# A change to a kernel

A Trainium2 kernel in raw Bass. Each change is traced through the code before it is run; then its result is given, and at the end why.

## The inputs

From the reference program:

~~~python
D_MODEL = 1024
BATCH = 1
SEQ = 512
DEPTH = 2
N_MIXERS = 2
RMS_EPS = 1e-6
LN_EPS = 1e-5
CHUNK = 128
A_WIDTH = 2 * D_MODEL
A_GROUPS = 8
A_GROUP_DIM = A_WIDTH // A_GROUPS
B_WIDTH = 3 * D_MODEL // 2
B_HEADS = 12
B_HEAD_DIM = B_WIDTH // B_HEADS
CONV_WIDTH = 4
RG_C = 8.0
N_A_LAYERS = (DEPTH + 1) // 2
N_B_LAYERS = DEPTH // 2
DEPTH_2 = 1
N_MEM = 256
EPS = 1e-6
FOX_HEADS = 8
FOX_HEAD_DIM = 64
FOX_WIDTH = FOX_HEADS * FOX_HEAD_DIM
Q_BLOCK = 128
GDN_HEADS = 4
GDN_HEAD_DIM = 128
GDN_WIDTH = GDN_HEADS * GDN_HEAD_DIM
CHUNK_2 = 64
MIX_WIDTH = FOX_WIDTH + GDN_WIDTH
IN_PROJ_SIZES = (FOX_WIDTH, FOX_WIDTH, FOX_WIDTH, FOX_HEADS,
                 GDN_WIDTH, GDN_WIDTH, GDN_WIDTH, GDN_WIDTH, GDN_HEADS, GDN_HEADS)
IN_PROJ_WIDTH = sum(IN_PROJ_SIZES)
SPLIT_POINTS = tuple(np.cumsum(IN_PROJ_SIZES)[:-1].tolist())
MEM_HEADS = 4
MEM_HEAD_DIM = D_MODEL // MEM_HEADS
D_FF = 2816
FFN_RESIDUAL_WEIGHT = 0.5
_drawn_inputs = setup_inputs
def setup_inputs(seed=0):
    out = dict(first_inputs(seed))
    for name, value in second_inputs(seed + 1).items():
        if name != "x":
            out[name + "_2"] = value
    return out
def setup_inputs(seed=0):
    import zlib
    import numpy as np
    out = dict(_drawn_inputs(seed))
    spreads = {}
    factors = {'a_ln_w': 3.056,
     'a_ln_b': 7.842,
     'b_gate_a_b': 8.0,
     'b_gate_x_b': 8.0,
     'ffn1_pre_norm_2': 3.209,
     'ffn1_post_norm_2': 4.552,
     'gdn_out_norm_2': 5.106,
     'mix_post_norm_2': 4.205,
     'mem_pre_norm_2': 4.91,
     'mem_kv_norm_2': 3.409,
     'mem_post_norm_2': 17.773,
     'ffn2_pre_norm_2': 87.209,
     'ffn2_post_norm_2': 158.943}
    for name, (base, spread) in spreads.items():
        noise = np.random.default_rng([zlib.crc32(name.encode()), seed]).standard_normal(out[name].shape)
        drawn = base * np.exp(spread * noise) if base else spread * noise
        out[name] = __import__('jax').numpy.asarray(drawn.astype(out[name].dtype))
    for name, factor in factors.items():
        out[name] = (out[name] * factor).astype(out[name].dtype)
    return out
~~~

## The kernel

This version passes the check below. Parts that the changes do not touch are left out, as marked.

~~~python
from contextlib import ExitStack
import numpy as np
import concourse.bass as bass
from concourse import mybir
F32 = mybir.dt.float32
F32R = mybir.dt.float32r
I32 = mybir.dt.int32
ALU = mybir.AluOpType
ACT = mybir.ActivationFunctionType
AX = mybir.AxisListType
P = 128
SEQ = 512
TOK = SEQ // P
D = 1024
KD = D // P
# ... lines 16 to 19 left out
KB = BW // P
FF = 2816
KF = FF // P
FOXH, FOXD = 8, 64
# ... lines 24 to 26 left out
MEM = 256
KM = MEM // P
MH, MHD = 4, 256
RMS_EPS = 1e-6
# ... lines 31 to 33 left out
SLOT = (0, 6, 12, 17)
# ... lines 35 to 42 left out
VEC = {}
# ... lines 44 to 50 left out
        self.name, self.rounds, self.tiles = name, rounds, tiles
# ... lines 52 to 55 left out
PHASES = [
# ... lines 57 to 63 left out
PH = {ph.name: ph for ph in PHASES}
def number(phases):
    base = 0
    for ph in phases:
# ... lines 68 to 87 stand in the diff
        eng.sem_inc(passed, 1)
def _members(kind, *parts):
    return [(f"{name}_{kind}", n) for name, n in parts]
STATS = ("s0", 1), ("s1", 1), ("s2", 1), ("s2b", 1), ("m", 1), ("f1", 1), ("s3", 1), ("mx", 1), ("s4", 1), ("mo", 1), ("s5", 1), ("f2", 1)
SPLITS = ("s0", KD), ("s1", KD), ("s2", KD), ("m", KD), ("s3", KD), ("m2", KD), ("s4", KD), ("s5", KD)
SQUARES = ("s0", KD), ("s1", KD), ("s2", 2 * KD), ("m", KD), ("s3", KD), ("s4", KD), ("s5", KD)
# ... lines 94 to 100 stand in the diff
    *(_members(kind, *FFNS) for kind in ("tg", "tu", "y", "yh", "yl")),
    _members("sg", *FFNS[1:]), _members("neg", ("lam", 1), ("rows", 1)), _members("exp", ("lam", 1), ("rows", 1)),
    *(_members(kind, ("gl", 2 * GH), ("go", GH)) for kind in ("sq", "sums", "diags", "spread", "scaled")),
    *([(f"b_{b}", n * KB), (f"g_{g}", n * 3 * GH)] for b, g, n in (("xb", "xb", 1), ("xc0", "c0", 1), ("taps", "taps", 2), ("xc", "conv", 1))),
    *(_members(kind, ("fx", FOXH * TOK), ("ma", MH * TOK)) for kind in ("s", "nm", "e", "p", "t", "pt")),
# ... lines 106 to 109 left out
class Sems:
    def __init__(self, nc, ctx):
        self.nc, self.ctx, self.made, self.key, self.start = nc, ctx, {}, {}, {}
        for members in SHARED:
            total = 0
# ... lines 115 to 122 left out
    def due(self, name, value):
        return self(name), value + self.start.get(name, 0)
class Chain:
    def __init__(self, eng, sem):
        self.eng, self.sem, self.at, self.n = eng, sem, 0, 0
    def __call__(self, instruction):
        instruction.then_inc(self.sem, 1)
        self.at = self.at + 1
# ... lines 131 to 134 left out
def build(nc, dram, out, phases=PHASES, dump=None):
# ... lines 136 to 138 left out
    with ctx:
# ... lines 140 to 142 left out
        X = place("residual", 0, [KD, SEQ])
        XH = place("x_hi", 16, [KD, SEQ], F32R)
        XL = place("x_lo", 32, [KD, SEQ], F32R)
        F = place("branch_out", 32, [KD, SEQ])
        YAT = 48
        RAW = place("raw_weights", 144, [2, RMAX, P])
        WH = place("weights_hi", 166, [RMAX, P], F32R)
        WL = place("weights_lo", 177, [RMAX, P], F32R)
        T = place("temps", 188, [7, SEQ])
        RB = place("rms_rows", 202, [SEQ])
        IDENT = place("ident", 204, [P])
        ONES = place("ones", 204.5, [P])
        V_ = place("vecs", 205, [NVEC])
        SM = place("small_cols", 206.5, [64])
        SC = place("scratch_cols", 206.75, [128])
        assert NVEC * 4 <= 1536
        def vec(name, k=0):
            return V_[:, bass.ds(VEC[name] + k, 1)] if not isinstance(k, int) else V_[:, VEC[name] + k:VEC[name] + k + 1]
        PS = [ctx.enter_context(nc.psum_tensor(f"bank{i}", [P, SEQ], F32))[:, :] for i in range(8)]
        S = Sems(nc, ctx)
        due = S.due
        units_ready, units_used = S("units_ready"), S("units_used")
        def wait(eng, sem, value):
            wait_alone(eng, sem, value, S("scalar_passed") if eng is nc.scalar else S("gpsimd_passed"))
        A_X = place("a_x", YAT, [KD, SEQ])
# ... lines 168 to 184 left out
        def sp_loads(sp):
            for ph in phases:
                src = dram[ph.name]
                def body(r, parity, pair, ph=ph, src=src):
                    if isinstance(r, int) and ph.base + r == 0:
                        at = 0
                        for j, n in enumerate(ph.units):
                            sp.dma_start(RAW[:, 0, at:at + n, :].rearrange("p t n -> p (t n)"), src[0][:, at * P:(at + n) * P]).then_inc(S(f"raw_first{j}"), 16)
                            at += n
                        return
                    if not (isinstance(r, int) and ph.base + r < 2):
                        sp.wait_ge(units_ready, 4 * (ph.base - 1) + 4 * r)
                    sp.dma_start(RAW[:, parity, 0:ph.tiles, :].rearrange("p t n -> p (t n)"), src[r]).then_inc(S(f"raw{parity}"), 16)
                rounds(sp, ph, body)
        def split_unit(pool, ph, r, j, parity):
            n, at = ph.units[j], sum(ph.units[:j])
# ... lines 201 to 226 left out
                def body(r, parity, pair, ph=ph, after_first=after_first):
                    very_first = isinstance(r, int) and ph.base + r == 0
                    if not very_first:
                        loaded(pool, ph, parity, pair)
                    for j in range(4):
                        if very_first:
                            pool.wait_ge(*due(f"raw_first{j}", 16))
                        split_unit(pool, ph, r, j, parity)
                    if first(r) and after_first:
                        after_first()
                rounds(pool, ph, body)
        def feature_tile(pe, ph, r, js, ps, xh, xl, ready=None):
            k, last_k = 0, sum(ph.units[j] for j in js) - 1
            for j in js:
                pe.wait_ge(units_ready, ph.used(r, j))
                for t in range(ph.units[j]):
                    if ready:
                        ready(k)
                    wh, wl = WH[:, SLOT[j] + t, :], WL[:, SLOT[j] + t, :]
# ... lines 246 to 250 left out
        def tile_pair(pe, ph, banks, xh, xl, ready):
            for k in range(KD):
                ready(k)
                for i in range(2):
# ... lines 255 to 257 left out
                    wh, wl = WH[:, SLOT[j] + t, :], WL[:, SLOT[j] + t, :]
# ... lines 259 to 264 left out
        def token_tiles(pe, ph, r, parity, banks, xh, xl, ready=None, free=None):
            for j in range(4):
# ... lines 267 to 270 left out
                wh = WH[:, SLOT[j]:SLOT[j] + 4, :].rearrange("p t n -> p (t n)")
                wl = WL[:, SLOT[j]:SLOT[j] + 4, :].rearrange("p t n -> p (t n)")
# ... lines 273 to 283 left out
        def pe_sum(pe, name, acc, ps, count=KD, ntok=TOK):
# ... lines 285 to 288 left out
        def pe_spread(pe, name, diag, ps, n=SEQ):
            pe.wait_ge(*due(f"{name}_diag", 1))
            nc.tensor.matmul(ps[:, 0:n], ONES[:, :], diag, start=True, stop=True).then_inc(S(f"{name}_rows"), 1)
        def inverse_root(step, out_, x, scratch):
            y, z, w = scratch
# ... lines 294 to 310 stand in the diff
                col.unsqueeze(2).to_broadcast([P, n, P]), ALU.mult).then_inc(S(f"{name}_diag"), 1)
        def act_split(act, name, k, parity, src, gain, ready, sq_scales=(None,)):
            ready()
            n = len(sq_scales)
            nc.scalar.activation(XH[:, k, :], src, ACT.Copy, scale=gain).then_inc(S(f"{name}_hi"), 1)
            for q, sc in enumerate(sq_scales):
                if not (isinstance(k, int) and k < 2):
                    wait(act, *due(f"{name}_added", (k - 1) * n))
                kw = {} if sc is None else {"scale": sc}
                nc.scalar.activation(T[:, 2 * q + parity, :], src, ACT.Square, **kw).then_inc(S(f"{name}_sq"), 1)
        def dve_split(dve, name, k, parity, src, gain, accs):
            dve.wait_ge(*due(f"{name}_hi", k + 1))
            nc.vector.scalar_tensor_tensor(out=XL[:, k, :], in0=src, scalar=gain, in1=XH[:, k, :].bitcast(F32), op0=ALU.mult, op1=ALU.subtract).then_inc(S(f"{name}_lo"), 1)
            n = len(accs)
# ... lines 325 to 335 stand in the diff
            nc.scalar.activation(dst, ps[:, 0:n], ACT.Copy).then_inc(S(f"{name}_rb"), 1)
        PV, PU, PO = PH["a_v"], PH["a_ug"], PH["a_out"]
        COL = SM[:, 0:4]
        MV = SM[:, 8:16].rearrange("p (t c) -> p t c", c=2)
        RSTD = SM[:, 16:20]
        def act_setup(act):
            for i in range(4):
                act.dma_start(A_X[:, 2 * i:2 * i + 2, :], dram["x"][:, 2 * i:2 * i + 2, :]).then_inc(S(f"x_in{i}"), 16)
# ... lines 344 to 348 left out
            for k in range(KD):
                act_split(act, "s0", k, k % 2, A_X[:, k, :], vec("norm0", k), lambda: wait(act, *due(f"x_in{k // 2}", 16)))
        def dve_setup(dve, step):
            nc.vector.memset(ONES[:, :], 1.0).then_inc(S("ones"), 1)
# ... lines 353 to 362 stand in the diff
            nc.gpsimd.affine_select(out=IDENT[:, :], in_=IDENT[:, :], compare_op=ALU.not_equal, fill=1.0, base=0,
                                    pattern=[[-1, P]], channel_multiplier=1).then_inc(S("ident"), 1)
# ... lines 365 to 384 left out
            def body(r, parity, pair):
                if parity:
                    if isinstance(r, int):
                        wait(act, *due("s0_diag", 1))
                    wait(act, units_used, PV.used(r, 3))
                    for i in range(TOK):
                        nc.scalar.activation(A_V[:, i, bass.ds(pair * SEQ, SEQ)], PS[i], ACT.Gelu_apprx_tanh, scale=COL[:, i:i + 1]).then_inc(S("a_v_free"), 1)
                    if isinstance(r, int):
                        act_rows(act, "s0", PS[6], RB[:, :])
# ... lines 394 to 396 left out
            def body(r, parity, pair):
                if parity:
                    for i in range(TOK):
                        dve.wait_ge(*due("a_v_free", pair * 4 + (i + 1)))
                        step(nc.vector.bn_stats(BN[:, i, pair, :], A_V[:, i, bass.ds(pair * SEQ, SEQ)]))
# ... lines 402 to 430 left out
            def body(r, parity, pair):
                wait(act, *due("a_tu", r + 1))
                nc.scalar.activation(T[:, 3, :], T[:, 0, :], ACT.Gelu_apprx_tanh).then_inc(S("a_gu"), 1)
                wait(act, *due("a_tg", r + 1))
                nc.scalar.activation(T[:, 4, :], T[:, 1, :], ACT.Tanh, scale=0.5).then_inc(S("a_th"), 1)
                wait(act, *due("a_y", r + 1))
                nc.scalar.activation(A_YH[:, r, :], T[:, 5, :], ACT.Copy).then_inc(S("a_yh"), 1)
# ... lines 438 to 469 left out
            def body(r, parity, pair):
                bank_free(pe, "a_x", r)
                feature_tile(pe, PO, r, range(4), PS[parity], A_YH, A_YL,
                             (lambda k: pe.wait_ge(*due("a_yl", k + 1))) if first(r) else None)
            rounds(pe, PO, body)
        def act_a_out(act):
            wait(act, *due("a_yl", KA))
            act.dma_start(X[:, :, :], dram["x"]).then_inc(S("x_again"), 16)
            rounds(act, PO, lambda r, parity, pair: act_split(
                act, "s1", r, parity, X[:, r, :], vec("norm1", r), lambda: wait(act, *due("a_x", r + 1))))
        def dve_a_out(dve, step):
            dve.wait_ge(*due("x_again", 16))
# ... lines 482 to 489 stand in the diff
        NG = SM[:, 24:32]
        def log1p_exp_neg_abs(dve, step, name, out_, x, e, s2):
# ... lines 492 to 518 left out
            nc.vector.tensor_tensor(NG, V_[:, VEC["normf"]:VEC["normf"] + KD], V_[:, VEC["ffn1_pre"]:VEC["ffn1_pre"] + KD], ALU.mult).then_inc(S("lru_cols"), 1)
# ... lines 520 to 552 left out
        def act_b_in(act):
# ... lines 554 to 579 left out
            def body(r, parity, pair):
# ... lines 581 to 584 left out
                nc.scalar.activation(B_XC[:, parity, :], B_XB[:, parity, XB0:XB0 + SEQ], ACT.Identity,
                                     scale=V_[:, bass.ds(VEC["conv"] + 3 * KB + r, 1)], bias=V_[:, bass.ds(VEC["conv_b"] + r, 1)]).then_inc(S("b_xc0"), 1)
# ... lines 587 to 596 left out
            round_y(last - 1)
            gate_activations(last, 1)
# ... lines 599 to 606 stand in the diff
            def conv(r, parity):
                dve.wait_ge(*due("b_xc0", r + 1))
# ... lines 609 to 670 left out
        def pe_b_out(pe):
            def products(bank, j, ts):
                for t in ts:
                    k = 3 * j + t
                    pe.wait_ge(*due("b_yl", k + 1))
                    wh, wl = WH[:, SLOT[j] + t, :], WL[:, SLOT[j] + t, :]
# ... lines 677 to 699 left out
        def act_b_out(act):
            rounds(act, PBO, lambda r, parity, pair: act_split(
                act, "s2", r, parity, X[:, r, :], NG[:, bass.ds(r, 1)], lambda: wait(act, *due("b_x", r + 1)),
                (None, vec("normf", r))))
        def dve_b_out(dve, step):
            def body(r, parity, pair):
# ... lines 706 to 713 stand in the diff
                if first(r):
                    pe.wait_ge(*due(before_bank[0], before_bank[1]))
                    tile_pair(pe, ph, PS[0:2], XH, XL, lambda k: pe.wait_ge(*due(f"{stat}_lo", k + 1)))
                    after_sum(0)
                    return
                for i, read in enumerate((f"{f}_tg", f"{f}_tu")):
                    bank_free(pe, read, r)
                    feature_tile(pe, ph, r, (2 * i, 2 * i + 1), PS[2 * parity + i], XH, XL)
                    if isinstance(r, int) and r == 1 and i == 0:
                        after_sum(1)
# ... lines 724 to 726 left out
            def body(r, parity, pair):
                wait(act, *due(f"{f}_tg", r + 1))
                nc.scalar.activation(T[:, 2, :], T[:, 0, :], ACT.Silu).then_inc(S(f"{f}_sg"), 1)
                wait(act, *due(f"{f}_y", r + 1))
                nc.scalar.activation(Y_H[:, r, :], T[:, 3, :], ACT.Copy).then_inc(S(f"{f}_yh"), 1)
# ... lines 732 to 734 left out
            def body(r, parity, pair):
                dve.wait_ge(units_used, ph.used(r, 1))
                nc.vector.tensor_tensor(T[:, 0, :], PS[2 * parity], RB[:, :], ALU.mult).then_inc(S(f"{f}_tg"), 1)
                dve.wait_ge(units_used, ph.used(r, 3))
                nc.vector.tensor_tensor(T[:, 1, :], PS[2 * parity + 1], RB[:, :], ALU.mult).then_inc(S(f"{f}_tu"), 1)
                dve.wait_ge(*due(f"{f}_tu", r + 1))
                dve.wait_ge(*due(f"{f}_sg", r + 1))
                nc.vector.tensor_tensor(T[:, 3, :], T[:, 1, :], T[:, 2, :], ALU.mult).then_inc(S(f"{f}_y"), 1)
                dve.wait_ge(*due(f"{f}_yh", r + 1))
                nc.vector.tensor_tensor(Y_L[:, r, :], T[:, 3, :], Y_H[:, r, :].bitcast(F32), ALU.subtract).then_inc(S(f"{f}_yl"), 1)
            rounds(dve, ph, body)
        def act_branch_tile(act, n, k, parity, src, to=F):
            nc.scalar.activation(to[:, k, :], src, ACT.Copy).then_inc(S(f"{n}_f"), 1)
# ... lines 748 to 760 stand in the diff
                if first(r):
                    pe.wait_ge(*due(f"{f}_tu", PH[f"{f}_up"].rounds))
                bank_free(pe, f"{n}_sq", r)
                feature_tile(pe, ph, r, range(4), PS[parity], Y_H, Y_L,
                             (lambda k: pe.wait_ge(*due(f"{f}_yl", k + 1))) if first(r) else None)
                if after and isinstance(r, int):
                    after(r)
            rounds(pe, ph, body)
        def act_ffn_down(act, f, n, after=None):
            ph = PH[f"{f}_down"]
            def body(r, parity, pair):
                wait(act, units_used, ph.used(r, 3))
                act_branch_tile(act, n, r, parity, PS[parity])
                if after and isinstance(r, int):
                    after(r)
            rounds(act, ph, body)
        def dve_ffn_down(dve, step, f, n, after=None):
            def body(r, parity, pair):
# ... lines 779 to 790 stand in the diff
        def pool_residuals(pool, n, gain, weight, f):
            for k in POOL_TILES:
                pool.wait_ge(*due(f"{n}_f", k + 1))
                nc.gpsimd.tensor_scalar(f[:, k, :], f[:, k, :], vec(gain, k), weight, ALU.mult, ALU.mult).then_inc(S("pool_scaled"), 1)
            pool.wait_ge(*due(f"{n}_rb", 1))
            pool.wait_ge(*due("pool_scaled", base_of[n] + len(POOL_TILES)))
            for i, k in enumerate(POOL_TILES):
                nc.gpsimd.tensor_tensor(f[:, k, :], f[:, k, :], RB[:, :], ALU.mult).then_inc(S("pool_scaled"), 1)
                pool.wait_ge(*due("pool_scaled", base_of[n] + len(POOL_TILES) + i + 1))
                nc.gpsimd.tensor_tensor(X[:, k, :], f[:, k, :], X[:, k, :], ALU.add).then_inc(S("pool_x"), 1)
        base_of = {"mo": 0, "f2": 2 * len(POOL_TILES)}
        def x_ready(n, k, pooled):
            if not pooled:
                return due(f"{n}_x", k + 1)
# ... lines 805 to 824 stand in the diff
                for q, acc in enumerate((ACC, ACC2)):
                    for t in range(TOK):
                        last = nc.tensor.matmul(PS[7][:, 4 * q + t:4 * q + t + 1], acc[:, t * P:(t + 1) * P], ONES[:, 0:1], start=True, stop=True)
                last.then_inc(S("s2_sum"), 1)
            else:
# ... lines 830 to 851 stand in the diff
        MKT = [(place("mem_k_t_a", 144 + 8, [3, MEM]), 3), (place("mem_k_t_b", 155 + 8, [3, MEM]), 3), (place("mem_k_t_c", YAT + 62.0625, [2, MEM]), 2)]
        MKT = [t[:, i, :] for t, n in MKT for i in range(n)]
# ... lines 854 to 856 left out
        MSQ, MACC, MDIAG, MROW = T[:, 2, :].rearrange("p (a b) -> p a b", b=MEM), T[:, 3, 0:MEM], T[:, 3, MEM:2 * MEM], T[:, 5, 0:MEM]
        MCOL = SM[:, 8:8 + KM]
# ... lines 859 to 878 left out
        def act_mem_norm(act, r):
            if r == 1:
                act_rows(act, "m", PS[4], MROW, n=MEM)
                for k in range(KD):
                    act.wait_ge(*due("m_scaled", k + 1))
# ... lines 884 to 891 stand in the diff
                    nc.vector.scalar_tensor_tensor(out=MK_RAW[:, k, :], in0=MK_RAW[:, k, :], scalar=vec("mem_kv", k), in1=MROW, op0=ALU.mult, op1=ALU.mult).then_inc(S("m_scaled"), 1)
                for k in range(KD):
# ... lines 894 to 897 left out
        def pe_mem_keys(pe):
            def body(r, parity, pair):
                if first(r):
                    pe.wait_ge(*due("m_lo", KD))
                for i in range(2):
                    if not (isinstance(r, int) and r < 2):
                        pe.wait_ge(*due("mk", r * 2 + (i - 3)))
                    feature_tile(pe, PMK, r, (2 * i, 2 * i + 1), key_bank(2 * parity + i), MK_HI, MK_LO)
                if first(r):
                    pe_sum(pe, "f1", ACC, PS[7])
                elif isinstance(r, int) and r == 1:
                    pe_spread(pe, "f1", DIAG, PS[6])
            rounds(pe, PMK, body)
        def act_mem_key(act, k):
            act.wait_ge(units_used, PMK.used(k // 2, 2 * (k % 2) + 1))
            nc.scalar.activation(MKT[k], key_bank(k), ACT.Copy).then_inc(S("mk"), 1)
# ... lines 914 to 920 stand in the diff
                if k < 4:
                    act_mem_key(act, 4 + k)
            act_join(act, "f1", "s3", "mix_pre", before)
        PFV, PFQ, PSM, PGQ, PGZ, PMO = (PH[n] for n in ("fox_v", "fox_qk", "small", "gdn_qkv", "gdn_z", "mix_out"))
        FQ = place("fox_q", YAT, [4, SEQ])
        FK = place("fox_k", YAT + 8, [4, SEQ])
        FV = place("fox_v_rows", YAT + 16, [TOK, SEQ])
        GQKV = place("gdn_qkv_t", YAT + 24, [12, SEQ])
        GZ = place("gdn_z_t", YAT + 48, [GH, SEQ])
# ... lines 930 to 964 left out
        def pe_mix_in(pe):
            def fox_v(r, parity, pair):
# ... lines 967 to 973 stand in the diff
                    pe_spread(pe, "s3", DIAG, PS[6])
            rounds(pe, PFV, fox_v)
            for r in range(2):
                for j in range(4):
# ... lines 978 to 988 stand in the diff
                    feature_tile(pe, PFQ, r, (2 * i, 2 * i + 1), PS[2 * parity + i], XH, XL)
            rounds(pe, PFQ, fox_qk)
        NCONV, NTILES = 3 * GH, 4 * GH
# ... lines 992 to 994 left out
        def pe_mix_half(pe, t, half):
# ... lines 996 to 1005 left out
            for q in range(4):
                k = 4 * half + q
                wh, wl, ps = WH[:, SLOT[j] + q, :], WL[:, SLOT[j] + q, :], PS[5 + t % 2]
# ... lines 1009 to 1023 left out
        def dve_mix_taps(dve, t):
            dve.wait_ge(*due("g_c0", t + 1))
            acc = T[:, 2 + t % 2, :]
            for tap in range(3):
                conv = nc.vector.scalar_tensor_tensor(out=acc, in0=G_XB[t % 2][:, 5 + tap:5 + tap + SEQ], scalar=vec("gconv", NCONV * tap + t), in1=acc, op0=ALU.mult, op1=ALU.add)
# ... lines 1029 to 1032 left out
        def dve_mix_gate(dve, t):
            to, x, name = (GQKV[:, t, :], T[:, 2 + t % 2, :], "g_qkv") if t < NCONV else (GZ[:, t - NCONV, :], T[:, 4 + t % 2, :], "g_zs")
# ... lines 1035 to 1041 left out
        def act_mix_end(act, t):
            if t < NCONV:
                act.wait_ge(*due("g_conv", t + 1))
                nc.scalar.activation(GQKV[:, t, :], T[:, 2 + t % 2, :], ACT.Tanh, scale=0.5).then_inc(S("g_th"), 1)
            else:
                act.wait_ge(*due("g_z", t - NCONV + 1))
                nc.scalar.activation(GZ[:, t - NCONV, :], T[:, 4 + t % 2, :], ACT.Tanh, scale=0.5).then_inc(S("g_th"), 1)
        def act_mix_in(act):
# ... lines 1050 to 1056 stand in the diff
            nc.scalar.activation(SM[64:68, 21:22], V_[64:68, VEC["a_log"]:VEC["a_log"] + 1], ACT.Exp).then_inc(S("a_exp"), 1)
            act_exp_neg(act, "rows", T[:, 4, :])
            act.wait_ge(*due("cols_t", 1))
            nc.scalar.activation(COLS[:, :, 0:100], PS[5].rearrange("p (t c) -> p t c", t=TOK)[:, :, 0:100], ACT.Copy).then_inc(S("cols"), 1)
        def pe_cols(pe):
            pe.wait_ge(*due("rows", 1))
            for i in range(TOK):
# ... lines 1064 to 1075 stand in the diff
            for pad in G_XB:
                step(nc.vector.memset(pad[:, 0:8], 0.0))
            log1p_exp_neg_abs(dve, step, "rows", LP, X_, E_, S2_)
            f, b, g, e = (slice(n, n + 8 if n == 0 else n + GH) for n in (F_ROWS, B_ROWS, G_ROWS, E_ROWS))
            step(nc.vector.scalar_tensor_tensor(out=E_[f, :], in0=X_[f, :], scalar=0.0, in1=LP[f, :], op0=ALU.min, op1=ALU.subtract))
# ... lines 1081 to 1090 left out
            nc.vector.tensor_tensor(R_[e, :].rearrange("p (n c) -> p n c", c=CH), chunks[:, :, CH - 1:CH].to_broadcast([GH, SEQ // CH, CH]), chunks, ALU.subtract).then_inc(S("rows"), 1)
# ... lines 1092 to 1101 left out
        def pe_fox(pe):
            pe.wait_ge(*due("fk", PFQ.rounds))
            for i in range(STEPS + 5):
                h, qt = divmod(i, TOK)
                if i < STEPS:
# ... lines 1107 to 1110 left out
                    n, rows = (qt + 1) * P, slice(64 * (h % 2), 64 * (h % 2) + 64)
# ... lines 1112 to 1330 left out
        def dve_gdn_products(dve, step):
            def decay_exponent(p):
# ... lines 1333 to 1339 stand in the diff
            step(nc.vector.tensor_scalar(NC[:, 0:16], NC[:, 0:16], GD ** -0.5, None, ALU.mult))
            dve_diags(dve, "gl", NC, 0)
# ... lines 1342 to 1546 left out
        def dve_chunks(dve, step):
# ... lines 1548 to 1550 left out
            for p in range(TOK):
# ... lines 1552 to 1561 left out
                    dve.wait_ge(*due("c_o", p - 1))
                nc.vector.tensor_tensor(GVN[:, p % 2, :], GU_[:, p, :], PS[p % 2], ALU.add).then_inc(S("c_vn"), 1)
# ... lines 1564 to 1570 stand in the diff
            dve_diags(dve, "go", cols, 0)
            dve.wait_ge(*due("go_gated", TOK))
            for h in range(GH):
                if h < GH - 1:
                    dve_diags(dve, "go", cols, h + 1)
                dve.wait_ge(*due("go_spread", h + 1))
                nc.vector.scalar_tensor_tensor(out=T[:, 4 + h % 2, :], in0=GO[:, h, :], scalar=vec("out_norm"), in1=PS[4 + h % 2], op0=ALU.mult, op1=ALU.mult).then_inc(S("go_scaled"), 1)
# ... lines 1578 to 1580 left out
        F2 = place("branch_out_2", YAT, [KD, SEQ])
# ... lines 1582 to 1588 left out
        def pe_branch(pe, ph, n, ready=None):
            def body(r, parity, pair):
                for i in range(2):
                    if not (isinstance(r, int) and r < 2):
                        pe.wait_ge(*due(f"{n}_sq", r * 2 + (i - 3)))
                    feature_tile(pe, ph, r, (2 * i, 2 * i + 1), PS[2 * parity + i], XH, XL, ready if first(r) and i == 0 else None)
            rounds(pe, ph, body)
        def act_branch(act, ph, n, to):
            def body(r, parity, pair):
                for i in range(2):
                    wait(act, units_used, ph.used(r, 2 * i + 1))
                    if not (isinstance(r, int) and r == 0):
                        wait(act, *due(f"{n}_added", r * 2 + (i - 1)))
                    nc.scalar.activation(to[:, r * 2 + i, :], PS[2 * parity + i], ACT.Copy).then_inc(S(f"{n}_f"), 1)
                    nc.scalar.activation(T[:, i, :], PS[2 * parity + i], ACT.Square).then_inc(S(f"{n}_sq"), 1)
            rounds(act, ph, body)
# ... lines 1605 to 1617 stand in the diff
            act.wait_ge(*due("mem_in", 32))
            for k in range(KD):
                nc.scalar.activation(MXH[:, k, :], MRAW[:, k, :], ACT.Copy, scale=vec("mem_kv", k)).then_inc(S("m2_hi"), 1)
# ... lines 1621 to 1625 left out
        def pe_mem_kv(pe):
# ... lines 1627 to 1638 left out
            def queries(r, parity, pair):
# ... lines 1640 to 1644 left out
                for i in range(2):
# ... lines 1646 to 1648 left out
                    if isinstance(r, int) and r == 1 and i == 0:
                        pe_spread(pe, "s4", DIAG, PS[6])
            rounds(pe, PMQ, queries)
        def act_mem_kv(act):
            def values(n):
                act.wait_ge(units_used, PMV.used(2 * n + 1, 3))
# ... lines 1655 to 1669 stand in the diff
                    dve.wait_ge(units_used, PMQ.used(r, 2 * i + 1))
                    nc.vector.scalar_tensor_tensor(out=MQ[:, r * 2 + i, :], in0=PS[2 * parity + i], scalar=MHD ** -0.5, in1=RB[:, :], op0=ALU.mult, op1=ALU.mult).then_inc(S("mq"), 1)
# ... lines 1672 to 1748 left out
        full = reached("ffn2_down")
# ... lines 1750 to 1836 left out
        def _(dve):
# ... lines 1838 to 1846 left out
            if reached("ffn1_down"):
                dve_between(dve, step)
# ... lines 1849 to 1855 stand in the diff
                dve_gdn_products(dve, step)
                dve_levels(dve, step)
                dve_chunks(dve, step)
                dve_mem_prepare(dve)
                dve_branch(dve, PMO, "mx")
            if reached("mem_o"):
# ... lines 1862 to 1873 stand in the diff
                dve.wait_ge(*due("f2_rb", 1))
                for k in range(KD):
                    if k not in POOL_TILES:
                        dve_residual(dve, step, "f2", k, "ffn2_post", 0.5, F, True)
# ... lines 1878 to 1890 left out
def layout(i):
# ... lines 1892 to 1908 left out
    FOX, GDN = FOXH * FOXD, GH * GD
    at = np.cumsum([0, FOX, FOX, FOX, FOXH, GDN, GDN, GDN, GDN, GH, GH])
# ... lines 1911 to 1951 left out
~~~

## The check

Each version is built for the chip and then run in the instruction-level simulator with its race detector on. The run must end, and the outputs must be finite and agree with the reference within bounds. A version can fail by a data race, a semaphore race, a deadlock, NaN or inf, wrong values, a read of memory that it has not written, or a refusal by the build. The simulator fills memory that was never written with NaN and refuses most reads of bytes that still belong to an earlier tile.

## Change 1, to the kernel above

~~~diff
--- before.py
+++ after.py
@@ -68,20 +68,24 @@
         ph.base = base
         base += ph.rounds
         assert ph.rounds % 2 == 0
-def rounds(eng, ph, body, step=None):
+def rounds(eng, ph, body, step=None, last_apart=False):
     before = step.n if step else 0
     for parity in range(2):
         body(parity, parity, 0)
     if ph.rounds > 2:
         per_pair = step.n - before if step else 0
-        with eng.Fori(1, ph.rounds // 2) as pair:
-            if per_pair:
-                step.at = pair * per_pair + before
-            for parity in range(2):
-                body(pair * 2 + parity, parity, pair)
+        if ph.rounds // 2 - last_apart > 1:
+            with eng.Fori(1, ph.rounds // 2 - last_apart) as pair:
+                if per_pair:
+                    step.at = pair * per_pair + before
+                for parity in range(2):
+                    body(pair * 2 + parity, parity, pair)
         if step:
             assert step.n == before + 2 * per_pair, "a pair's steps differ from the peeled pair's"
             step.at = step.n = before + per_pair * (ph.rounds // 2)
+        if last_apart:
+            for parity in range(2):
+                body(ph.rounds - 2 + parity, parity, ph.rounds // 2 - 1)
 def wait_alone(eng, sem, value, passed):
     eng.wait_ge(sem, value)
     if not isinstance(value, int):
@@ -94,7 +98,7 @@
 BRANCHES = ("f1", KD), ("mx", KD), ("mo", KD), ("f2", KD)
 FFNS = ("a", KA), ("ffn1", KF), ("ffn2", KF)
 SHARED = [
-    _members("sum", *(s for s in STATS if s[0] != "s2b")), _members("diag", *STATS), _members("rows", *STATS), _members("rb", *STATS),
+    _members("sum", *(s for s in STATS if s[0] != "s2b")), _members("diag", *STATS), _members("rows", *STATS), _members("rb", *(s for s in STATS if s[0] not in ("s2", "f1", "mx"))),
     _members("hi", *SPLITS), _members("lo", *SPLITS), _members("sq", *SQUARES), _members("added", *SQUARES),
     *(_members(kind, *BRANCHES) for kind in ("f", "sq", "added")),
     _members("x", ("f1", KD), ("mx", KD), ("mo", KD - 3), ("f2", KD - 3)),
@@ -294,17 +298,22 @@
             step(nc.vector.tensor_scalar(y.bitcast(I32), x.bitcast(I32), -0.5, float(0x5F3759DF), ALU.mult, ALU.add))
             step(nc.vector.tensor_scalar(w, x, -0.5, None, ALU.mult))
             for i in range(3):
-                step(nc.vector.tensor_tensor(z, y, y, ALU.mult))
-                step(nc.vector.tensor_tensor(z, z, w, ALU.mult))
+                step(nc.vector.tensor_tensor(z, y, w, ALU.mult))
+                step(nc.vector.tensor_tensor(z, z, y, ALU.mult))
                 step(nc.vector.scalar_tensor_tensor(out=out_ if i == 2 else y, in0=z, scalar=1.5, in1=y, op0=ALU.add, op1=ALU.mult))
-        def scratch(n, k=3):
-            return [SC[:, i * 32:i * 32 + n] for i in range(k)]
-        def dve_column(dve, step, name, ps, col, width, eps, n=TOK):
+        def scratch(n):
+            return [PS[7][:, 128:128 + n], SC[:, 0:n], SC[:, 32:32 + n]]
+        def bank_cols(n, i=0):
+            return PS[7][:, 224 + 32 * i:224 + 32 * i + n]
+        def dve_column(dve, step, name, ps, width, eps, n=TOK, col=None):
             dve.wait_ge(*due(f"{name}_sum", 1))
-            x = SC[:, 96:96 + n]
+            x = PS[7][:, 96:96 + n]
             step(nc.vector.tensor_scalar(x, ps, 1.0 / width, eps, ALU.mult, ALU.add))
-            inverse_root(step, col, x, scratch(n))
-        def dve_diag(dve, step, name, col, diag, n=TOK):
+            inverse_root(step, bank_cols(n), x, scratch(n))
+            if col is not None:
+                step(nc.vector.tensor_copy(col, bank_cols(n)))
+        def dve_diag(dve, step, name, diag, n=TOK, at=0):
+            col = bank_cols(n, at)
             nc.vector.tensor_tensor(
                 diag.rearrange("p (a b) -> p a b", b=P),
                 IDENT[:, :].unsqueeze(1).to_broadcast([P, n, P]),
@@ -325,11 +334,13 @@
             for q, acc in enumerate(accs):
                 dve.wait_ge(*due(f"{name}_sq", k * n + (q + 1)))
                 sq = T[:, 2 * q + parity, :]
+                bank, total = acc
                 if first(k):
-                    nc.vector.tensor_copy(acc, sq).then_inc(S(f"{name}_added"), 1)
+                    nc.vector.tensor_copy(bank, sq).then_inc(S(f"{name}_added"), 1)
                 else:
                     dve.wait_ge(*due(f"{name}_added", (k - 1) * n + q + 1))
-                    nc.vector.tensor_tensor(acc, acc, sq, ALU.add).then_inc(S(f"{name}_added"), 1)
+                    to = total if isinstance(k, int) and k == KD - 1 else bank
+                    nc.vector.tensor_tensor(to, bank, sq, ALU.add).then_inc(S(f"{name}_added"), 1)
         ACC, ACC2, DIAG = T[:, 4, :], T[:, 5, :], T[:, 6, :]
         def act_rows(act, name, ps, dst, n=SEQ):
             wait(act, *due(f"{name}_rows", 1))
@@ -353,10 +364,10 @@
             dve.wait_ge(*due("vecs_in", 16))
             for k in range(KD):
                 dve.wait_ge(*due(f"x_in{k // 2}", 16))
-                dve_split(dve, "s0", k, k % 2, A_X[:, k, :], vec("norm0", k), [ACC])
+                dve_split(dve, "s0", k, k % 2, A_X[:, k, :], vec("norm0", k), [(PS[5], ACC)])
             dve.wait_ge(*due("ident", 2))
-            dve_column(dve, step, "s0", PS[7][:, 0:4], COL, D, RMS_EPS)
-            dve_diag(dve, step, "s0", COL, DIAG)
+            dve_column(dve, step, "s0", PS[7][:, 0:4], D, RMS_EPS, col=COL)
+            dve_diag(dve, step, "s0", DIAG)
         def pool_setup(pool):
             nc.gpsimd.memset(IDENT[:, :], 0.0).then_inc(S("ident"), 1)
             pool.wait_ge(*due("ident", 1))
@@ -482,8 +493,8 @@
             def body(r, parity, pair):
                 dve.wait_ge(units_used, PO.used(r, 3))
                 nc.vector.tensor_tensor(X[:, r, :], PS[parity], X[:, r, :], ALU.add).then_inc(S("a_x"), 1)
-                dve_split(dve, "s1", r, parity, X[:, r, :], vec("norm1", r), [ACC])
-            rounds(dve, PO, body)
+                dve_split(dve, "s1", r, parity, X[:, r, :], vec("norm1", r), [(PS[5], ACC)])
+            rounds(dve, PO, body, last_apart=True)
         PB, PBO = PH["b_in"], PH["b_out"]
         LC = place("lru_cols", 207.25, [4, KB])
         N4, P4, HBA, HBX = (LC[:, i, :] for i in range(4))
@@ -599,8 +610,8 @@
             side_and_root(last, 1)
             round_y(last)
         def dve_b_in(dve, step):
-            dve_column(dve, step, "s1", PS[7][:, 0:4], COL, D, RMS_EPS)
-            dve_diag(dve, step, "s1", COL, DIAG)
+            dve_column(dve, step, "s1", PS[7][:, 0:4], D, RMS_EPS)
+            dve_diag(dve, step, "s1", DIAG)
             def side(r, parity):
                 dve.wait_ge(units_used, PB.used(r, 3))
                 nc.vector.tensor_tensor(B_TG[:, parity, :], PS[2 * parity + 1], RB[:, :], ALU.mult).then_inc(S("b_tg"), 1)
@@ -706,8 +717,8 @@
                 dve.wait_ge(units_used, PBO.used(r, 3))
                 nc.vector.tensor_tensor(X[:, r, :], PS[parity], X[:, r, :], ALU.add).then_inc(S("b_x"), 1)
                 dve.wait_ge(*due("b_x", r + 1))
-                dve_split(dve, "s2", r, parity, X[:, r, :], NG[:, bass.ds(r, 1)], [ACC, ACC2])
-            rounds(dve, PBO, body)
+                dve_split(dve, "s2", r, parity, X[:, r, :], NG[:, bass.ds(r, 1)], [(PS[4], ACC), (PS[5], ACC2)])
+            rounds(dve, PBO, body, last_apart=True)
         def pe_ffn_up(pe, f, stat, before_bank, after_sum):
             ph = PH[f"{f}_up"]
             def body(r, parity, pair):
@@ -748,13 +759,16 @@
             if not (isinstance(k, int) and k < 2):
                 wait(act, *due(f"{n}_added", k - 1))
             nc.scalar.activation(T[:, parity, :], src, ACT.Square).then_inc(S(f"{n}_sq"), 1)
+        SUM_BANK = {"f1": 6, "mx": 6, "mo": 5, "f2": 5}
         def dve_branch_tile(dve, n, k, parity):
+            bank = PS[SUM_BANK[n]]
             dve.wait_ge(*due(f"{n}_sq", k + 1))
             if first(k):
-                nc.vector.tensor_copy(ACC, T[:, parity, :]).then_inc(S(f"{n}_added"), 1)
+                nc.vector.tensor_copy(bank, T[:, parity, :]).then_inc(S(f"{n}_added"), 1)
             else:
                 dve.wait_ge(*due(f"{n}_added", k))
-                nc.vector.tensor_tensor(ACC, ACC, T[:, parity, :], ALU.add).then_inc(S(f"{n}_added"), 1)
+                to = ACC if isinstance(k, int) and k == KD - 1 else bank
+                nc.vector.tensor_tensor(to, bank, T[:, parity, :], ALU.add).then_inc(S(f"{n}_added"), 1)
         def pe_ffn_down(pe, f, n, after=None):
             ph = PH[f"{f}_down"]
             def body(r, parity, pair):
@@ -779,12 +793,12 @@
                 dve_branch_tile(dve, n, r, parity)
                 if after and isinstance(r, int):
                     after(r)
-            rounds(dve, PH[f"{f}_down"], body)
-            dve_column(dve, step, n, PS[7][:, 0:4], COL, D, RMS_EPS)
-            dve_diag(dve, step, n, COL, DIAG)
+            rounds(dve, PH[f"{f}_down"], body, last_apart=True)
+            dve_column(dve, step, n, PS[7][:, 0:4], D, RMS_EPS)
+            dve_diag(dve, step, n, DIAG)
         def dve_residual(dve, step, n, k, gain, weight, f, pooled=False):
-            t = T[:, 5, :]
-            step(nc.vector.scalar_tensor_tensor(out=t, in0=f[:, k, :], scalar=vec(gain, k), in1=RB[:, :], op0=ALU.mult, op1=ALU.mult))
+            t = PS[7]
+            step(nc.vector.scalar_tensor_tensor(out=t, in0=f[:, k, :], scalar=vec(gain, k), in1=PS[6], op0=ALU.mult, op1=ALU.mult))
             nc.vector.scalar_tensor_tensor(out=X[:, k, :], in0=t, scalar=weight, in1=X[:, k, :], op0=ALU.mult, op1=ALU.add).then_inc(S(f"{n}_x"), 1)
             dve.wait_ge(*x_ready(n, k, pooled))
         POOL_TILES = (2, 4, 7)
@@ -805,20 +819,20 @@
             if k in POOL_TILES:
                 return due("pool_x", base_of[n] // 2 + POOL_TILES.index(k) + 1)
             return due(f"{n}_x", k + 1 - sum(q < k for q in POOL_TILES))
-        def dve_join(dve, step, n, gain, weight, nxt, next_gain, f=F, pooled=False):
-            dve.wait_ge(*due(f"{n}_rb", 1))
-            for k in range(KD):
-                if not (pooled and k in POOL_TILES):
+        def dve_join(dve, step, n, gain, weight, nxt, next_gain, bank, f=F, pooled=False):
+            dve.wait_ge(*due(f"{n}_rb" if pooled else f"{n}_rows", 1))
+            for k in range(KD + 1):
+                if k < KD and not (pooled and k in POOL_TILES):
                     dve_residual(dve, step, n, k, gain, weight, f, pooled)
-                dve.wait_ge(*x_ready(n, k, pooled))
-                dve_split(dve, nxt, k, k % 2, X[:, k, :], vec(next_gain, k), [ACC])
+                if k >= 1:
+                    dve.wait_ge(*x_ready(n, k - 1, pooled))
+                    dve_split(dve, nxt, k - 1, (k - 1) % 2, X[:, k - 1, :], vec(next_gain, k - 1), [(bank, ACC)])
         def act_join(act, n, nxt, next_gain, before=None, pooled=False):
             for k in range(KD):
                 if before:
                     before(k)
                 act_split(act, nxt, k, k % 2, X[:, k, :], vec(next_gain, k), lambda: wait(act, *x_ready(n, k, pooled)))
-        C2, CF = SM[:, 4:8], SM[:, 20:24]
-        RB1 = T[:, 6, :]
+        C2, CF = bank_cols(TOK), bank_cols(TOK, 1)
         def pe_between(pe, i):
             if i == 0:
                 pe.wait_ge(*due("s2_added", 2 * KD))
@@ -830,22 +844,21 @@
                 pe_spread(pe, "s2", T[:, 0, :], PS[6])
                 pe_spread(pe, "s2b", T[:, 1, :], PS[5])
         def dve_between(dve, step):
-            dve_column(dve, step, "s2", PS[7][:, 0:4], C2, D, RMS_EPS)
-            x = SC[:, 96:100]
-            step(nc.vector.tensor_tensor(x, C2, C2, ALU.mult))
+            dve_column(dve, step, "s2", PS[7][:, 0:4], D, RMS_EPS, col=SM[:, 4:8])
+            x, x_bank = SM[:, 20:24], PS[7][:, 96:100]
+            step(nc.vector.tensor_tensor(x, C2, SM[:, 4:8], ALU.mult))
             step(nc.vector.tensor_tensor(x, x, PS[7][:, 4:8], ALU.mult))
-            step(nc.vector.tensor_scalar(x, x, 1.0 / D, RMS_EPS, ALU.mult, ALU.add))
-            inverse_root(step, CF, x, scratch(TOK))
-            step(nc.vector.tensor_tensor(CF, CF, C2, ALU.mult))
-            dve_diag(dve, step, "s2", C2, T[:, 0, :])
-            dve_diag(dve, step, "s2b", CF, T[:, 1, :])
-            dve.wait_ge(*due("s2_rb", 1))
+            step(nc.vector.tensor_scalar(x_bank, x, 1.0 / D, RMS_EPS, ALU.mult, ALU.add))
+            inverse_root(step, CF, x_bank, scratch(TOK))
+            step(nc.vector.tensor_tensor(CF, CF, SM[:, 4:8], ALU.mult))
+            dve_diag(dve, step, "s2", T[:, 0, :])
+            dve_diag(dve, step, "s2b", T[:, 1, :], at=1)
+            dve.wait_ge(*due("s2_rows", 1))
             for k in range(KD):
-                last = nc.vector.scalar_tensor_tensor(out=X[:, k, :], in0=X[:, k, :], scalar=vec("normf", k), in1=RB1, op0=ALU.mult, op1=ALU.mult)
+                last = nc.vector.scalar_tensor_tensor(out=X[:, k, :], in0=X[:, k, :], scalar=vec("normf", k), in1=PS[6], op0=ALU.mult, op1=ALU.mult)
             last.then_inc(S("x2"), 1)
             dve.wait_ge(*due("s2b_rb", 1))
         def act_between(act):
-            act_rows(act, "s2", PS[6], RB1)
             act_rows(act, "s2b", PS[5], RB[:, :])
             act.dma_start(MK_RAW[:, :, :], dram["mem"]).then_inc(S("mem_in"), 16)
         PMK = PH["mem_k"]
@@ -884,8 +897,8 @@
                     nc.scalar.activation(MK_HI[:, k, :], MK_RAW[:, k, :], ACT.Copy).then_inc(S("m_hi"), 1)
         def dve_mem_norm(dve, step, r):
             if r == 0:
-                dve_column(dve, step, "m", PS[5][:, 0:KM], MCOL, D, RMS_EPS, n=KM)
-                dve_diag(dve, step, "m", MCOL, MDIAG, n=KM)
+                dve_column(dve, step, "m", PS[5][:, 0:KM], D, RMS_EPS, n=KM, col=MCOL)
+                dve_diag(dve, step, "m", MDIAG, n=KM)
             else:
                 dve.wait_ge(*due("m_rb", 1))
                 for k in range(KD):
@@ -914,7 +927,6 @@
         def act_mem_keys(act):
             for k in range(4):
                 act_mem_key(act, k)
-            act_rows(act, "f1", PS[6], RB[:, :])
             def before(k):
                 if k == 4:
                     act.wait_ge(units_used, PMK.used(3, 3))
@@ -967,7 +979,7 @@
                 if first(r):
                     pe.wait_ge(*due("f1_sq", KD))
                     pe.wait_ge(*due("mk", KD))
-                token_tiles(pe, PFV, r, parity, PS[0:4], XH, XL, lambda k: pe.wait_ge(*due("s3_lo", k + 1)))
+                token_tiles(pe, PFV, r, parity, PS[2:6], XH, XL, lambda k: pe.wait_ge(*due("s3_lo", k + 1)))
                 if first(r):
                     pe_sum(pe, "s3", ACC, PS[7])
                 else:
@@ -978,11 +990,13 @@
                     k = 4 * r + j
                     pe.wait_ge(units_ready, PSM.used(r, j))
                     wh, wl = WH[:, SLOT[j], :], WL[:, SLOT[j], :]
-                    nc.tensor.matmul(PS[4], wh, XH[:, k, :], start=k == 0, stop=False)
-                    nc.tensor.matmul(PS[4], wl, XH[:, k, :], start=False, stop=False)
-                    nc.tensor.matmul(PS[4], wh, XL[:, k, :], start=False, stop=k == KD - 1).then_inc(units_used, 1)
+                    nc.tensor.matmul(PS[1], wh, XH[:, k, :], start=k == 0, stop=False)
+                    nc.tensor.matmul(PS[1], wl, XH[:, k, :], start=False, stop=False)
+                    nc.tensor.matmul(PS[1], wh, XL[:, k, :], start=False, stop=k == KD - 1).then_inc(units_used, 1)
             def fox_qk(r, parity, pair):
                 if first(r):
+                    pe.wait_ge(*due("rows_x", 1))
+                elif isinstance(r, int) and r == 1:
                     pe.wait_ge(*due("fv", TOK))
                 for i, read in enumerate(("fq", "fk")):
                     bank_free(pe, read, r)
@@ -1050,7 +1064,7 @@
             act.wait_ge(*due("s3_diag", 1))
             act.wait_ge(units_used, PFV.used(1, 3))
             for i in range(TOK):
-                nc.scalar.activation(FV[:, i, :], PS[i], ACT.Copy, scale=COL[:, i:i + 1]).then_inc(S("fv"), 1)
+                nc.scalar.activation(FV[:, i, :], PS[2 + i], ACT.Copy, scale=COL[:, i:i + 1]).then_inc(S("fv"), 1)
             act_rows(act, "s3", PS[6], RB[:, :])
             act.wait_ge(*due("rows_x", 1))
             nc.scalar.activation(T[B_ROWS:B_ROWS + GH, 3, :], T[B_ROWS:B_ROWS + GH, 2, :], ACT.Tanh, scale=0.5).then_inc(S("beta_tanh"), 1)
@@ -1064,12 +1078,12 @@
                 last = nc.tensor.transpose(PS[5][:, i * P:i * P + 100], R_[0:100, i * P:(i + 1) * P], IDENT[0:100, 0:100])
             last.then_inc(S("cols_t"), 1)
         def dve_mix_in(dve, step):
-            dve_column(dve, step, "s3", PS[7][:, 0:4], COL, D, RMS_EPS)
-            dve_diag(dve, step, "s3", COL, DIAG)
+            dve_column(dve, step, "s3", PS[7][:, 0:4], D, RMS_EPS, col=COL)
+            dve_diag(dve, step, "s3", DIAG)
             dve.wait_ge(*due("s3_rb", 1))
             X_, LP, E_, S2_ = T[:, 2, :], T[:, 6, :], T[:, 4, :], T[:, 5, :]
             dve.wait_ge(units_used, PSM.used(1, 3))
-            step(nc.vector.tensor_tensor(X_, PS[4], RB[:, :], ALU.mult))
+            step(nc.vector.tensor_tensor(X_, PS[1], RB[:, :], ALU.mult))
             nc.vector.tensor_scalar(X_, X_, vec("small_bias"), None, ALU.add).then_inc(S("rows_x"), 1)
             dve.wait_ge(*due("rows_x", 1))
             step(nc.vector.memset(R_[:, :], 0.0))
@@ -1333,7 +1347,7 @@
                 for h in range(GH):
                     last = nc.vector.tensor_scalar(T[:, DEC[p % 2], h * P:(h + 1) * P], GR[:, h, tile_of(p)], COLS[:, p, G_ROWS + h:G_ROWS + h + 1], 0.0, ALU.subtract, ALU.min)
                 last.then_inc(S("g_dec"), 1)
-            x = SC[:, 96:128]
+            x = PS[7][:, 96:128]
             dve.wait_ge(*due("gl_sums", 8))
             step(nc.vector.tensor_scalar(x, PS[7][:, 0:32], 4 * RMS_EPS, None, ALU.add))
             inverse_root(step, NC, x, scratch(32))
@@ -1564,7 +1578,7 @@
                 if p < TOK - 1:
                     dve.wait_ge(*due("c_kv", p + 1))
                     nc.vector.tensor_tensor(GST[:, (p + 1) % 2, :], GST[:, (p + 1) % 2, :], PS[4 + p % 2], ALU.add).then_inc(S("c_st"), 1)
-            x, cols = SC[:, 96:112], SM[:, 32:48]
+            x, cols = PS[7][:, 96:112], SM[:, 32:48]
             dve.wait_ge(*due("go_sums", GH))
             step(nc.vector.tensor_scalar(x, PS[7][:, 0:16], 4.0 / GD, 4 * RMS_EPS, ALU.mult, ALU.add))
             inverse_root(step, cols, x, scratch(16))
@@ -1605,13 +1619,15 @@
         def dve_branch(dve, ph, n):
             def body(r, parity, pair):
                 for i in range(2):
+                    bank = PS[SUM_BANK[n]]
                     dve.wait_ge(*due(f"{n}_sq", r * 2 + (i + 1)))
                     if first(r) and i == 0:
-                        nc.vector.tensor_copy(ACC, T[:, i, :]).then_inc(S(f"{n}_added"), 1)
+                        nc.vector.tensor_copy(bank, T[:, i, :]).then_inc(S(f"{n}_added"), 1)
                     else:
                         dve.wait_ge(*due(f"{n}_added", r * 2 + i))
-                        nc.vector.tensor_tensor(ACC, ACC, T[:, i, :], ALU.add).then_inc(S(f"{n}_added"), 1)
-            rounds(dve, ph, body)
+                        to = ACC if isinstance(r, int) and r == ph.rounds - 1 and i == 1 else bank
+                        nc.vector.tensor_tensor(to, bank, T[:, i, :], ALU.add).then_inc(S(f"{n}_added"), 1)
+            rounds(dve, ph, body, last_apart=True)
         def act_mem_prepare(act):
             act.wait_ge(units_used, PMO.used(0, 0))
             act.dma_start(MRAW[:, :, :], dram["mem"]).then_inc(S("mem_in"), 16)
@@ -1655,15 +1671,14 @@
                 for i in range(KM):
                     nc.scalar.activation(MVR[:, i, n * SEQ:(n + 1) * SEQ], PS[4 + i], ACT.Copy, scale=MCOL[:, i:i + 1]).then_inc(S("mv"), 1)
             values(0)
-            act_rows(act, "mx", PS[6], RB[:, :])
             act_join(act, "mx", "s4", "mem_pre", lambda k: values(1) if k == 4 else None)
             act_rows(act, "s4", PS[6], RB[:, :])
         def dve_mem_kv(dve, step):
-            dve_column(dve, step, "mx", PS[7][:, 0:4], COL, D, RMS_EPS)
-            dve_diag(dve, step, "mx", COL, DIAG)
-            dve_join(dve, step, "mx", "mix_post", 1.0, "s4", "mem_pre", f=F2)
-            dve_column(dve, step, "s4", PS[7][:, 0:4], COL, D, RMS_EPS)
-            dve_diag(dve, step, "s4", COL, DIAG)
+            dve_column(dve, step, "mx", PS[7][:, 0:4], D, RMS_EPS)
+            dve_diag(dve, step, "mx", DIAG)
+            dve_join(dve, step, "mx", "mix_post", 1.0, "s4", "mem_pre", PS[3], f=F2)
+            dve_column(dve, step, "s4", PS[7][:, 0:4], D, RMS_EPS)
+            dve_diag(dve, step, "s4", DIAG)
             dve.wait_ge(*due("s4_rb", 1))
             def queries(r, parity, pair):
                 for i in range(2):
@@ -1849,7 +1864,7 @@
                 dve_ffn_up(dve, step, "ffn1")
                 dve_mem_squares(dve)
                 dve_ffn_down(dve, step, "ffn1", "f1", lambda r: dve_mem_norm(dve, step, r))
-                dve_join(dve, step, "f1", "ffn1_post", 0.5, "s3", "mix_pre")
+                dve_join(dve, step, "f1", "ffn1_post", 0.5, "s3", "mix_pre", PS[0])
             if reached("mix_out"):
                 dve_mix_in(dve, step)
                 dve_fox(dve, step)
@@ -1862,12 +1877,12 @@
                 dve_mem_kv(dve, step)
                 dve_mem_attention(dve, step)
                 dve_branch(dve, PMEMO, "mo")
-                dve_column(dve, step, "mo", PS[7][:, 0:4], COL, D, RMS_EPS)
-                dve_diag(dve, step, "mo", COL, DIAG)
-                dve_join(dve, step, "mo", "mem_post", 1.0, "s5", "ffn2_pre", f=F2, pooled=full)
+                dve_column(dve, step, "mo", PS[7][:, 0:4], D, RMS_EPS)
+                dve_diag(dve, step, "mo", DIAG)
+                dve_join(dve, step, "mo", "mem_post", 1.0, "s5", "ffn2_pre", PS[4], f=F2, pooled=full)
             if reached("ffn2_down"):
-                dve_column(dve, step, "s5", PS[7][:, 0:4], COL, D, RMS_EPS)
-                dve_diag(dve, step, "s5", COL, DIAG)
+                dve_column(dve, step, "s5", PS[7][:, 0:4], D, RMS_EPS)
+                dve_diag(dve, step, "s5", DIAG)
                 dve.wait_ge(*due("s5_rb", 1))
                 dve_ffn_up(dve, step, "ffn2")
                 dve_ffn_down(dve, step, "ffn2", "f2")
~~~

### Trace

1. Inventory, in diff order.
- `rounds`: new `last_apart`; the loop shrinks by one pair and the last pair is emitted with Python-int `r`.
- `SHARED`: `s2`, `f1`, `mx` leave the `rb` group.
- `inverse_root`, `scratch`, `bank_cols`, `dve_column`, `dve_diag`: x, y and the result move to PS[7] columns 96.., 128.., 224..; an optional SBUF copy.
- `dve_split`: accumulates in a bank, and the last add goes to ACC.
- Setup, a_out and b_in: s0 and s1 accumulate in PS[5]; a_out gets `last_apart`.
- b_out: PS[4] and PS[5], `last_apart`.
- `dve_branch_tile`: `SUM_BANK` 6, 6, 5, 5.
- `dve_ffn_down`: `last_apart`. `dve_residual`: t in PS[7], rows from PS[6].
- `dve_join`: split delayed by one tile, new `bank`, waits on rows where not pooled.
- between: s2 rows read from PS[6]; RB1 gone. `dve_mem_norm`: bank columns, MCOL copy. `act_mem_keys`: f1 rows copy gone.
- mix_in: fox_v in PS[2:6], small projection in PS[1], new waits in fox_qk, `fv` reads PS[2+i].
- gl and go roots: x in PS[7]. `dve_branch`: bank sum, `last_apart`. mem_kv and tail: s4 in PS[3], s5 in PS[4].

2. `rounds` with 8 rounds: `8 // 2 - 1` is 3, so `Fori(1, 3)` runs pairs 1 and 2 (r = 2..5), then bodies 6 and 7 follow as ints. With 4 rounds the bound is 1, no loop is emitted, and r = 2, 3 follow. Each round is executed once. With 8 rounds the type of r changes in the last pair, so every `isinstance(r, int)` test in a body given `last_apart` must be revisited (step 6).

3. Can the last add miss ACC? `k == KD - 1` holds for int r = 7 in a_out, b_out and ffn_down. `dve_branch` tests `r == ph.rounds - 1 and i == 1`, which is r = 3, with 2·4 = 8 tiles. Joins use Python ints throughout. ACC is written once before `*_added` reaches 8 (for `s2`, 16). Closed.

4. Are the PSUM operands legal? The Trainium skill's PSUM page says VectorE may take one tensor input from PSUM, a second being read as zeros. With y in PS[7] and z, w in SC: `z, y, w` has one, `z, z, y` has one, and `in0=z ... in1=y` has one. `C2, SM[:, 4:8]`, `CF, SM[:, 4:8]` and `x, PS[7][:, 4:8]` with x in SM have one each. The residual reads PS[6] with SBUF f, then PS[7] with SBUF X. The accumulations pair a bank with T. All are 4-byte types. Columns 96..127, 128..159 and 224..287 do not overlap. Closed.

5. Does the delayed split in `dve_join` lose an F tile, XL and F both being placed at 32? XL[k-1] is written after residual k, hence after residual k-1 read F[k-1]. ScalarE needs X[k-1], which residual k-1 supplies before split k-1 waits on `hi`. No cycle arises.

6. Which `last_apart` bodies test for int? `dve_a_out` and `dve_b_out` contain only the add and the split. `dve_ffn_down` contains:
`if after and isinstance(r, int): after(r)`.
For ffn1 the caller passes `lambda r: dve_mem_norm(dve, step, r)`. Before the change r was an int only for 0 and 1. Now `after` runs for r = 0, 1, 6 and 7.

7. What does the callback do at 6 and 7? `if r == 0:` makes the column and diagonal; `else:` does everything else. So r = 1, 6 and 7 all run
`scalar_tensor_tensor(out=MK_RAW[:, k, :], in0=MK_RAW[:, k, :], scalar=vec("mem_kv", k), in1=MROW, ...).then_inc(S("m_scaled"), 1)`
for 8 tiles, then the second loop `for k in range(KD)`, whose body is left out. PE waits `m_lo` for KD and then reads MK_LO, so that loop is the apparent producer of MK_LO and `m_lo`. MK_RAW is scaled in place three times and `m_scaled` reaches 24.
Do the ScalarE and PE callbacks repeat? Their `rounds(pe, ph, body)` and `rounds(act, ph, body)` have no `last_apart`, so r is an int only for 0 and 1, and `act_mem_norm` copies MK_HI once. The repeat is on VectorE alone.
Does it block? `m_rb` at 1 remains met and the eight `m_hi` increments have arrived. No deadlock follows here.

8. Is the repeat ordered with the readers? The pass at r = 7 follows `dve_branch_tile`, which waits `f1_sq` at 8; ScalarE gives that after waiting on PE's `units_used` for down-round 7. PE, having issued that round, enters `pe_mem_keys`, whose first condition is `pe.wait_ge(*due("m_lo", KD))`. The r = 1 pass met it long before. Then `feature_tile(pe, PMK, r, ..., MK_HI, MK_LO)` reads MK_LO, held back only by weight units.
Meanwhile VectorE waits for the ScalarE copy and square of tile 7, adds, rescales eight MK_RAW tiles and makes the eight MK_LO tiles again.
Does `pe_sum(pe, "f1", ...)` separate them? It comes after PE's first key-round products in program order, so it cannot hold those back. Nothing printed orders the r = 7 writes of MK_LO before or after these reads. This is an unordered access to the same SBUF bytes.

9. Are there further effects? `SPLITS` puts `("m", KD)` directly before `("s3", KD)` in the shared `lo` semaphore. Sixteen surplus `m_lo` increments cover s3's whole range of 8, so PE's `s3_lo` waits pass early and fox_v may read XL before VectorE writes it: another unordered access, met later. MK_LO made from a MK_RAW scaled again also no longer matches MK_HI, so the keys would be wrong too. The early `s3_lo` waits come after the first key round.

10. mix_in. fox_v moves to PS[2:6] and keeps its wait on `mk` KD. The map `key_bank` is left out, so bank 0's freedom from keys during the s3 join cannot be checked. The small projection fills PS[1], read by `X_` before `rows_x`; fox_qk round 0 reuses PS[0:2] after `rows_x`, and round 1 reuses PS[2:4] after `fv` TOK. `rows_x` needs `s3_rb` and the small products, all earlier in PE order, so no cycle.

11. Removed copies. `s2` and `f1` readers now wait `*_rows`, raised by PE's spread matmul itself, and read PS[6]. PS[6] as f1's sum bank is last read by the add that raises `f1_added` to 8, which the f1 sum and spread follow. For `mo` and `f2` the spread lines are left out. `dve_branch` has no callback, so its int rounds 2 and 3 repeat nothing.

12. Weighing. The bank moves close where printed lines allow. The certain fault is the repeated `dve_mem_norm` at rounds 6 and 7. Its first consequence should be the VectorE rewrite of MK_LO racing PE's first key-round reads. The early `s3_lo` waits come after it, and the wrong key values would show only in the outputs. The forecast is a data race, with a semaphore race or wrong values as the less likely first report.

Verdict before the run: it fails with a data race (chance of passing: 3 in 100).

### Result

The version read memory that it had not written, or went out of bounds.

~~~text
RuntimeError: Attempt to read data for sbuf tensor mem_key_raw_85 (id: 42) accessed memory that's potentially conflicting with
  - mem_key_lo_86 (line 146, 
~~~

## Trying a fix

Steps 6 and 7 found it: `after(r)` reaches `dve_mem_norm` again at rounds 6 and 7. The message, cut at line 146, is that repeat: its read of `mem_key_raw` (`MK_RAW`) meets bytes since likely taken over by `mem_key_lo` (`MK_LO`). The callback must run only in rounds 0 and 1.

~~~diff
--- before.py
+++ after.py
@@ -792,5 +792,5 @@
             def body(r, parity, pair):
                 dve_branch_tile(dve, n, r, parity)
-                if after and isinstance(r, int):
+                if after and isinstance(r, int) and r < 2:
                     after(r)
             rounds(dve, PH[f"{f}_down"], body, last_apart=True)
~~~

With `r < 2` the column and the scaling each run once, so `m_scaled` and `m_lo` stop at 8 and `MK_RAW` is not read again after `MK_LO` is written. The peeled last pair keeps its integer `r`, so `ACC` still receives the final sum. No count or space grows. The remaining risk is a bank conflict that the early stop hid, above all `PS[0]` against the left-out `key_bank`, or the banks around the memory attention. A pass is likelier than not. Chance of passing: 82 in 100.

The patched version passed the check.

The patched version passed, which bears out that the callback belongs to rounds 0 and 1; it was not run on a chip. The patch cures the fault and gives up no overlap and no part of the change. Another place would be `dve_mem_norm` itself, ignoring later rounds. That `m_lo` stops at 8 and that `MK_RAW` "is not read again after `MK_LO` is written" rest on left-out lines; inside round 1 that order is not shown.

## Why change 1 failed

The deciding rule is the stated check's: most reads of bytes that belong to another tile are refused, and this VectorE read is one of them. If the left-out loop of `dve_mem_norm` writes MK_LO, VectorE's own program order is enough to bring the repeated read after the first low-part writes, so the refusal needs no race. Before the change the loop index of rounds 6 and 7 was not a Python int, and `isinstance(r, int)` kept the callback to rounds 0 and 1.

A chip would be harmed (not run, and taking the left-out loop to be the producer of MK_LO and `m_lo`, one increment a tile): the repeat scales low-part data as raw keys, rewrites MK_LO from it against an unchanged MK_HI, and raises `m_lo` by sixteen extra. `SPLITS` puts `("s3", KD)` next in that group, so `s3_lo` waits would be met early.

The trace in hindsight. Steps 6 and 7 found the cause. Step 7 went wrong in its consequence: "MK_RAW is scaled in place three times" assumes that MK_RAW still holds its own data at r = 6. That was never checked; steps 7 and 8 asked who makes and who reads MK_LO, not who owns the bytes that the repeated instruction reads. Step 8 then looked only at r = 7, and step 12 took the unordered MK_LO access there for the first consequence, although the repeat at r = 6 comes earlier on the same engine. Step 12's forecast of a data race was therefore wrong, and a refused read was not among its candidates. Step 9's "MK_LO made from a MK_RAW scaled again" repeats the assumption.

The placements of MK_RAW and MK_LO are left out, so the overlap could not be read off. The repeated in-place read could be, and with it a refusal as a candidate first result.

Step 9's surplus of sixteen stands as an inference: the `m_lo` increments are in left-out lines, and PE's printed wait for `m_lo` at KD implies eight of them a pass. The patched version does not have it, nor step 8's race, since both come from the repeated calls.

To carry over. When a loop's last rounds are peeled and its index becomes a Python int there, check every `isinstance(r, int)` test in the body; for a callback that runs again, ask first whether its in-place inputs still own their bytes.
